# A change to a kernel

A Trainium2 kernel in raw Bass. Each change is traced through the code before it is run; then its result is given, and at the end why.

## The inputs

From the reference program:

~~~python
D_MODEL = 1024
BATCH = 1
SEQ = 256
DEPTH = 1
N_META = 16
EPS = 1e-6
BLOCK = 128
D_RNN = D_MODEL
RG_BLOCKS = 8
RG_BS = D_RNN // RG_BLOCKS
CONV_W = 4
RG_C = 8.0
MLA_HEADS = 16
Q_LORA = 384
KV_LORA = 256
QK_NOPE = 64
QK_ROPE = 32
V_DIM = 64
ROPE_BASE = 10000.0
PEER_HEADS = 8
PEER_NKEYS = 128
PEER_EXPERTS = PEER_NKEYS * PEER_NKEYS
PEER_QDIM = 256
PEER_TOPK = 16
IN_SIZES = (D_RNN, D_RNN, Q_LORA, KV_LORA, QK_ROPE, D_MODEL, D_MODEL)
IN_SPLITS = tuple(int(s) for s in np.cumsum(IN_SIZES)[:-1])
D_IN = int(sum(IN_SIZES))
DEPTH_2 = 2
N_A_LAYERS = DEPTH_2 // 2
N_B_LAYERS = DEPTH_2 - N_A_LAYERS
D_FF = ((8 * D_MODEL // 3) + 127) // 128 * 128
CONV_WIDTH = 31
HEAD_DIM = 128
N_HEADS = D_MODEL // HEAD_DIM
MOBA_BLOCK = 256
MOBA_TOPK = 3
Q_CHUNK = 32
RMS_EPS = 1e-6
LN_EPS = 1e-5
MACARON_WEIGHT = 0.5
NEG_INF = -1e30
_drawn_inputs = setup_inputs
def setup_inputs(seed=0):
    out = dict(first_inputs(seed))
    for name, value in second_inputs(seed + 1).items():
        if name != "x":
            out[name + "_2"] = value
    return out
def setup_inputs(seed=0):
    import zlib
    import numpy as np
    out = dict(_drawn_inputs(seed))
    spreads = {}
    factors = {'norm1_g': 3.36,
     'rg_ba': 8.0,
     'rg_bx': 6.246,
     'q_norm_g': 6.457,
     'kv_norm_g': 6.664,
     'final_g': 4.05,
     'ffn_norm_post_2': 3.606,
     'mix_norm_pre_2': 3.025,
     'mix_norm_post_2': 2.845,
     'conv_ln_b_2': 2.671,
     'kv_norm_2': 4.657,
     'norm2_g': 5.156,
     'conv_b_in_2': 4.89,
     'conv_b_dw_2': 3.556}
    for name, (base, spread) in spreads.items():
        noise = np.random.default_rng([zlib.crc32(name.encode()), seed]).standard_normal(out[name].shape)
        drawn = base * np.exp(spread * noise) if base else spread * noise
        out[name] = __import__('jax').numpy.asarray(drawn.astype(out[name].dtype))
    for name, factor in factors.items():
        out[name] = (out[name] * factor).astype(out[name].dtype)
    return out
~~~

## The kernel

This version passes the check below. Parts that the changes do not touch are left out, as marked.

~~~python
import numpy as np
import concourse.bass as bass
from concourse import mybir
from contextlib import ExitStack
F32 = mybir.dt.float32
F32R = mybir.dt.float32r
BF16 = mybir.dt.bfloat16
I32 = mybir.dt.int32
U32 = mybir.dt.uint32
ALU = mybir.AluOpType
AF = mybir.ActivationFunctionType
AX = mybir.AxisListType
# ... lines 13 to 96 left out
    def at(self, k, n=256):
        o = self.step * k + (8 if k else 0) + self.tokens
        return slice(o - n, o)
# ... lines 100 to 108 left out
    def wait_ge(self, sem, v):
        if self.seen.get(sem.name, 0) < v:
            self.seen[sem.name] = v
            self.e.wait_ge(sem, v)
# ... lines 113 to 119 left out
SHARED = {
# ... lines 121 to 135 left out
    "attention2_a": ("aexp", "atcp", "oh", "v2out"),
# ... lines 137 to 139 left out
class Marks:
# ... lines 141 to 146 left out
    def sig(self, kind, *key, by=1, also=None):
        name = SHARE.get(kind, kind)
        self.n[name] = self.n.get(name, 0) + by
        self.table[(kind,) + key] = (name, self.n[name])
        if also is not None:
            self.table[also] = (name, self.n[name])
        return Dry() if self.dry else self.sem(name), by
    def at(self, kind, *key):
        if self.dry:
            return Dry(), 0
        name, v = self.table[(kind,) + key]
        return self.sem(name), v
def build(nc, w, xin_d, vec_d, keys_d, cst_d, bin_d, wdw_d, out_d):
    with ExitStack() as ctx:
# ... lines 161 to 163 left out
        sig, at = M.sig, M.at
# ... lines 165 to 234 left out
        sb(p1, "skip5", [128, 40])
        OA = Input(sb(p1, "OA", [128, 2, 2112], F32R))
        Qb = [scr[:, 256 * i:256 * i + 256] for i in range(2)]
        Pb = [scr[:, 512 + 416 * i:928 + 416 * i] for i in range(3)]
        exp0 = col(1)
        lz, lw, lq, lm, ls2, ls4, bah, bxh = (col(8) for _ in range(8))
        mse1, r1 = col(3), col(3)
        e1, msk, rk = col(3), col(3), col(3)
        msq, rq = col(2), col(2)
        nmx, rsum, rinv = col(32), col(32), col(32)
        p1.close()
        pb = ExitStack()
        coefA = sb(pb, "coefA", [128, 64, 96, 4])
        pc = ExitStack()
        s12 = sb(pc, "s12", [128, 2, 16, 128])
        keys = sb(pc, "keys", [128, 256])
        iota50 = sb(pc, "iota50", [128, 50])
        tv = sb(pc, "tv", [128, 16, 16])
        iv = sb(pc, "iv", [128, 16, 16], U32)
        ivf = sb(pc, "ivf", [128, 16, 16])
        cand = sb(pc, "cand", [128, 8, 50])
        code = sb(pc, "code", [128, 8, 50])
        cv = sb(pc, "cv", [128, 8, 16])
        pos = sb(pc, "pos", [128, 8, 16], U32)
        posf = sb(pc, "posf", [128, 8, 16])
        oh = [sb(pc, "oh%d" % i, [128, 8, 50]) for i in range(2)]
        rs8 = sb(pc, "rs8", [128, 8])
        gsel = sb(pc, "gsel", [128, 2, 128])
        csel = sb(pc, "csel", [128, 2, 128])
        csi = sb(pc, "csi", [128, 256], I32)
        cs1 = sb(pc, "cs1", [128, 256], I32)
        pc.close()
        coefB = sb(pb, "coefB", [128, 64, 32, 4])
        eg = sb(pb, "eg", [128, 3, 256])
        e1T, e2T, gT = eg[:, 0, :], eg[:, 1, :], eg[:, 2, :]
        iota = sb(pb, "iota", [128, 128])
# ... lines 271 to 276 stand in the diff
        po.close()
        coef01 = [sb(pb, "coef01%d" % i, [128, 512], F32R) for i in range(2)]
        mse2, r2 = col(2), col(2)
        pb.close()
        nsm[0] = 0
        p3 = ctx.enter_context(ExitStack())
        hT = sb(p3, "hT3", [128, 8, 256])
        sb(p3, "skip6", [128, 56])
        XA = Input(sb(p3, "XA3", [128, 2, 2112], F32R))
        fg = sb(p3, "fg", [128, 8, 256])
        sg = [sb(p3, "sg%d" % i, [128, 256]) for i in range(4)]
        hd = [sb(p3, "hd%d" % i, [128, 256]) for i in range(4)]
        sq = [sb(p3, "sq%d" % i, [128, 256]) for i in range(2)]
        sq2 = [sb(p3, "sqb%d" % i, [128, 256]) for i in range(2)]
        accA = sb(p3, "accA", [128, 256])
        accB = sb(p3, "accB", [128, 256])
        dg = sb(p3, "dg", [128, 256])
        rb = sb(p3, "rb", [128, 256])
        Fraw = sb(p3, "Fraw", [128, 768])
        sb(p3, "skip7", [128, 24])
        Fh = sb(p3, "Fh", [128, 768], F32R)
        Fl = sb(p3, "Fl", [128, 768], F32R)
        sb(p3, "skip8", [128, 48])
        Ih = sb(p3, "Ih", [128, 768], F32R)
        Il = sb(p3, "Il", [128, 768], F32R)
        WF = sb(p3, "WF", [128, 3, 1024])
        binb = sb(p3, "binb", [128, 2048])
        pw = ExitStack()
        wdw = sb(pw, "wdw", [32, 1024])
        FW = sb(pw, "FW", [32, 384])
        pw.close()
        Fw = sb(p3, "Fw", [128, 768])
        sb(p3, "skipF", [128, 640])
        distf = sb(p3, "distf", [128, 384])
        dist = sb(p3, "dist", [128, 384], BF16)
        slope = sb(p3, "slope", [128, 8, 128], BF16)
# ... lines 313 to 349 left out
        FX = [XA, XB, XA, XA]
        NEXT = {"o0": ("x0", XB, "mpre", 0, "cin", AT["cin"] // 8), "oc": ("x1", XB, "fpre", 8, "f1", AT["gu1"] // 8),
# ... lines 352 to 458 left out
        def tensor_program(e):
# ... lines 460 to 475 left out
            def tell(instruction, tag):
                n = at_tile[0]
                if n % 8 == 0:
                    instruction.then_inc(*sig("unit", n // 8 - 1, also=tag))
                elif ends_result(tag):
                    instruction.then_inc(*sig("tile", n - 1, also=tag))
# ... lines 482 to 567 left out
            for k in range(2):
                wh, wl = take(("wv", k, 0), 8)
                for i, b in enumerate(vb):
# ... lines 571 to 576 left out
                    if i == 5:
                        last.then_inc(*sig("unit", at_tile[0] // 8 - 1, also=("V", 5) if k else None))
# ... lines 579 to 661 left out
                if m < 4:
                    q.wait_ge(*(at("pexp", 15), at("ptcp", 15), at("pmcp", 15), at("oal", 7))[m])
                last = mm(slot(m), ident[:, :], hT1[:, m, :], m < 4)
            for (_, k, m) in hybrid("wo", 8, range(8), KO):
                if k == KO and m >= 4:
                    q.wait_ge(*at("h1sq", m - 4))
                    q.wait_ge(*at("x2l", m - 4))
                q.wait_ge(*at("mixl", k))
                tile(slot(m), ("wo", k, m), XB.both(k), False)
            def scores(m):
                q.wait_ge(*at("qT", m))
                q.wait_ge(*at("keys"))
                for a in range(2):
                    if m % 4 == 0:
                        q.wait_ge(*(at("s12", a, m - 4) if m else (at("r2bc"), at("mixa", 7))[a]))
                    last = mm(ps[2 + a][:, (m % 4) * 128:(m % 4) * 128 + 128], qT[m % 2][:, a * 128:a * 128 + 128],
                              keys[:, (m % 2) * 128:(m % 2) * 128 + 128], m % 4 == 0)
                last.then_inc(*sig("scq", m))
            for m in range(16):
                q.wait_ge(*(at("qT", m - 2) if m >= 2 else at("mixa", 4 + m)))
                for k in range(8):
                    q.wait_ge(*at("x2l", k))
                    tile(ps[m % 2][:, 0:256], ("wq", k, m), XQ.both(k), k == 0)
                if m == 0:
                    q.wait_ge(*at("mixa", 6))
                    q.wait_ge(*at("h1acc", 7))
                    col_sums(ps[2], "n2", acc1, (0, 128))
                if m == 1:
                    spread(ps[2], "n2", r2, two)
                if m >= 1:
                    scores(m - 1)
            scores(15)
            def groups(u):
                for a in range(2):
                    if u == when["turn%d" % a]:
# ... lines 697 to 704 stand in the diff
                    pt = ps[2 + g % 2]
                    q.wait_ge(*at("onea", g))
                    q.wait_ge(*at("oneb", g))
                    if g < 2:
                        q.wait_ge(*at("turned", g))
                    else:
                        q.wait_ge(*at("gmul", g - 2))
                    for i in range(4):
                        last = mm(pt[:, 128 * i:128 * i + 128], oneA[g % 2][:, i, :], oneB[g % 2][:, i, :], i == 0)
                    last.then_inc(*sig("group", g))
            for n in range(8):
                q.wait_ge(*at("n2l", n))
            for b in range(128):
                pair, i = divmod(b, 2)
                pt = ps[pair % 2]
                groups(at_tile[0] // 8)
                if i == 0:
                    if pair < 2:
                        q.wait_ge(*at("qT", 14 + pair))
                    else:
                        q.wait_ge(*(at("times", pair - 2) if groups_by(pair - 2) else at("gelu", pair - 2)))
                for k in range(8):
                    tile(pt[:, 256 * i:256 * i + 256], ("u", k, b), XB.both(k), k == 0 and i == 0)
            for b in range(VL):
                q.wait_ge(*at("coefl", b))
                for m in range(8):
                    tile(slot(m), ("v", b, m), coef_slot(b), False)
            for m in range(8):
                for b in range(VL, 128):
                    q.wait_ge(*at("coefl", b))
                    if b == VL and m >= 4:
                        q.wait_ge(*at("x2sq", m - 4))
                    tile(slot(m), ("v", b, m), coef_slot(b), False)
            def pre_sums(name, t):
                begin()
                q.wait_ge(*at("acc", t, 7))
                col_sums(ps[5], name, accB, (0, 128))
            def gate_up(f, j, ks, a):
                X = FX[f]
                for k in ks:
                    q.wait_ge(*at("xlo", "f%d" % f, k))
                    tile(ps[GB[j % 6]][:, 256 * a:256 * a + 256], ("gu%d" % f, k, j + NF * a), X.both(k),
# ... lines 747 to 769 left out
            def ffn(f):
                gu, dn, o, X = "gu%d" % f, "dn%d" % f, "o%d" % f, FX[f]
                name = "f%d" % f
                unit([ps[GB[j]][:, 256 * a:256 * a + 256] for j in range(4) for a in range(2)],
                     [(gu, 0, m) for j in range(4) for m in (j, NF + j)], X.both(0),
# ... lines 775 to 832 left out
            def mix_out(tag, name, X, part, ko):
                for (_, k, m) in hybrid(tag, 8, range(8), ko):
                    if tag == "cout" and k == 0:
                        if m == 0:
                            unit([slot(i) for i in range(8)], [(tag, 0, i) for i in range(8)], X.both(0),
# ... lines 838 to 846 left out
                    tile(slot(m), (tag, k, m), X.both(k), k == 0 and m < 4)
# ... lines 848 to 926 left out
            def cin_all(k):
# ... lines 928 to 937 left out
                last.then_inc(*sig("unit", at_tile[0] // 8 - 1, also=("cin", k)))
            def cin_rest(m, wd, pts):
                n = 2 * wd // 128
                for k in range(8):
# ... lines 942 to 948 left out
                    if at_tile[0] % 8 == 0:
                        last.then_inc(*sig("unit", at_tile[0] // 8 - 1, also=("cinr", m) if k == 7 else None))
# ... lines 951 to 1011 left out
            for k in range(8):
                wh, wl = take(("kv", k, 0), 8)
                for a in range(2):
                    xh, xl = x_half(k, a)
                    for hf in range(2):
# ... lines 1017 to 1020 left out
                        if a == 1 and hf == 1:
                            last.then_inc(*sig("unit", at_tile[0] // 8 - 1, also=("V2", 3) if k == 7 else None))
# ... lines 1023 to 1061 left out
            mix_out("o2", "oa", XB, ("oh", "ol"), KO_ATT)
            ffn(3)
        def vector_program(e):
# ... lines 1065 to 1078 left out
            def mean_square(name, mse, sums, scale, add):
                q.wait_ge(*at("sums", name))
                if add is None:
                    e.tensor_scalar(mse, sums, scale, EPS, ALU.mult, ALU.add).then_inc(*sig("mse", name))
                else:
                    e.scalar_tensor_tensor(mse, sums, scale, add, ALU.mult, ALU.add).then_inc(*sig("mse", name))
            def log_sigmoid(p):
# ... lines 1086 to 1090 left out
                if p == 10:
                    q.wait_ge(*at("lexp"))
                    e.tensor_scalar(lw, lz, 2.0, None, ALU.add).then_inc(*sig("lseries", "w"))
# ... lines 1094 to 1101 left out
                for d in {12: (17, 15), 14: (13, 11, 9), 16: (7, 5, 3)}.get(p, ()):
                    q.wait_ge(*at("lseries", d + 2))
                    e.scalar_tensor_tensor(lq, lq, 1.0 / d, lw, ALU.add, ALU.mult).then_inc(*sig("lseries", d))
                if p == 18:
                    q.wait_ge(*at("lseries", 3))
                    e.scalar_tensor_tensor(lq, lq, 1.0, lz, ALU.add, ALU.mult).then_inc(*sig("lseries", 1))
# ... lines 1108 to 1124 left out
            def conv_inputs(p):
                for m in range(8):
# ... lines 1127 to 1131 left out
                    if p == 2 * (8 + m) + 1:
                        q.wait_ge(*at("c0", m))
                        e.scalar_tensor_tensor(c, x[:, 2:274], V("cw", 8 + m), c, ALU.mult, ALU.add).then_inc(*sig("c1", m))
                        q.wait_ge(*at("c1", m))
                        e.scalar_tensor_tensor(c, x[:, 3:275], V("cw", 16 + m), c, ALU.mult, ALU.add).then_inc(*sig("c2", m))
# ... lines 1137 to 1139 left out
            def compressed(p):
# ... lines 1141 to 1157 left out
                if p == 24:
# ... lines 1159 to 1161 left out
                    e.tensor_tensor(krep[:, :], krep[:, :], sink[:, :], ALU.add).then_inc(*sig("ksum"))
# ... lines 1163 to 1176 left out
            def gates(p):
                for n in range(8):
# ... lines 1179 to 1182 left out
                    if p == 33 + 3 * n:
                        q.wait_ge(*at("thx", n))
                        e.scalar_tensor_tensor(cT[:, n, :], tmp[4 + n % 2], 1.0, cT[:, n, :], ALU.add, ALU.mult).then_inc(*sig("input", n))
# ... lines 1186 to 1189 left out
            def recurrence(p):
                for n in range(8):
                    if p == 35 + 3 * n:
                        q.wait_ge(*at("texp", n))
                        e.scalar_tensor_tensor(sqT[:, n, :], eT[:, n, :], 1.0, thT[:, n, :], ALU.add, ALU.mult).then_inc(*sig("rec2", n))
                    if p == ROOT[n]:
                        q.wait_ge(*at("sqrt", n // 2))
                        q.wait_ge(*at("decay", n))
                        e.scalar_tensor_tensor(sqT[:, n, :], eT[:, n, :], 1.0, sqT[:, n, :], ALU.add, ALU.mult).then_inc(*sig("rec1", n))
                    if p == SCAN[n]:
                        q.wait_ge(*at("decay", n))
                        q.wait_ge(*at("gain", n))
                        e.tensor_tensor_scan(thT[:, n, :], eT[:, n, :], cT[:, n, :], 0.0, ALU.mult, ALU.add).then_inc(*sig("scan", n))
            def attention_tiles(p):
# ... lines 1204 to 1207 left out
                for h in range(16):
# ... lines 1209 to 1219 left out
                    if p == ceil4(mate_end(h)) and h >= 8:
# ... lines 1221 to 1223 left out
                        e.scalar_tensor_tensor(sigR[:, m, :], sigR[:, m, :], 1.0, ps[b2][:, 0:256], ALU.add, ALU.mult).then_inc(*sig("mate", h))
                for m in range(8):
                    if p == ceil4(522 + 2 * m):
                        q.wait_ge(*at("ao", 7, m))
                        q.wait_ge(*at("tanha", m))
                        e.scalar_tensor_tensor(sigA[:, m, :], sigA[:, m, :], 1.0, slot0(m), ALU.add, ALU.mult).then_inc(*sig("mixa", m))
# ... lines 1230 to 1232 left out
            def attention_steps(p):
                for h in range(16):
                    if p == head_at(h, HMAX):
                        pt = ps[4 * (h % 2)]
                        q.wait_ge(*at("score", h))
                        e.tensor_reduce(nmx[:, 2 * h:2 * h + 1], pt[:, 0:144], AX.X, ALU.max, negate=True)
                        e.tensor_reduce(nmx[:, 2 * h + 1:2 * h + 2], pt[:, 144:416], AX.X, ALU.max, negate=True).then_inc(*sig("hmax", h))
# ... lines 1240 to 1253 left out
                        e.scalar_tensor_tensor(XB.low(m), sigR[:, m, :], 0.5, f32(XB.high(m)), ALU.mult, ALU.subtract).then_inc(*sig("mixl", m))
            def queries(p):
                if p == 152:
                    mean_square("n2", mse2, ps[2][:, 0:2], 1.0 / D, None)
                for n in range(8):
                    if p == 156 + 2 * n:
                        q.wait_ge(*at("r2bc"))
                        e.scalar_tensor_tensor(nrm[n % 2], slot(n), V("norm2", n), gtmp[:, 256:512], ALU.mult, ALU.mult).then_inc(*sig("nrm", n))
                        q.wait_ge(*at("n2h", n))
                        e.tensor_tensor(XB.low(n), nrm[n % 2], f32(XB.high(n)), ALU.subtract).then_inc(*sig("n2l", n))
            def top16(op, key, rows):
                for i, (src, v, ix) in enumerate(rows):
                    if op == 0:
                        e.max(v[:, 0:8], src).then_inc(*sig("best", key, i))
                    if op == 1:
                        q.wait_ge(*at("best", key, i))
                        e.max_index(ix[:, 0:8], v[:, 0:8], src)
                    if op == 2:
                        e.match_replace(src, v[:, 0:8], src, NEG).then_inc(*sig("struck", key, i))
                    if op == 3:
                        q.wait_ge(*at("struck", key, i))
                        e.max(v[:, 8:16], src).then_inc(*sig("next", key, i))
                    if op == 4:
                        q.wait_ge(*at("next", key, i))
                        e.max_index(ix[:, 8:16], v[:, 8:16], src).then_inc(*sig("places", key, i))
            def pair_sums(dst, X, done):
                o = 0
                for i in range(8):
                    c = 16 // (i + 1)
                    e.tensor_tensor(dst[:, :, o:o + c], X[:, :, 1, 0:c], X[:, :, 0, i:i + 1].to_broadcast([128, 8, c]), ALU.add)
                    o += c
                e.tensor_tensor(dst[:, :, 42:50], X[:, :, 0, 8:16], X[:, :, 1, 0:1].to_broadcast([128, 8, 8]), ALU.add).then_inc(*done)
            def routing(a, s):
                gs = gsel[:, a, :].rearrange("p (h k) -> p h k", k=16)
                if s < 20:
                    g, op = divmod(s, 5)
# ... lines 1290 to 1297 stand in the diff
                    pair_sums(cand, tv[:, :, :].rearrange("p (h s) k -> p h s k", s=2), sig("cand", a))
                if s == 21:
                    Fi = ivf[:, :, :].rearrange("p (h s) k -> p h s k", s=2)
                    Ii = iv[:, :, :].rearrange("p (h s) k -> p h s k", s=2)
                    e.tensor_copy(Fi[:, :, 1, :], Ii[:, :, 1, :])
                    e.tensor_scalar(Fi[:, :, 0, :], Ii[:, :, 0, :], 128.0, None, ALU.mult).then_inc(*sig("indices", a))
                    q.wait_ge(*at("indices", a))
                    pair_sums(code, Fi, sig("code", a))
                if 22 <= s < 32:
                    g, op = divmod(s - 22, 5)
                    q.wait_ge(*at("cand", a))
                    top16(op, ("pair", a, g), [(cand[:, h, :], cv[:, h, :], pos[:, h, :]) for h in range(4 * g, 4 * g + 4)])
                if s == 32:
                    q.wait_ge(*at("places", ("pair", a, 1), 3))
                    e.tensor_tensor(gs, cv[:, :, :], cv[:, :, 0:1].to_broadcast([128, 8, 16]), ALU.subtract).then_inc(*sig("gsub", a))
                    e.tensor_copy(posf[:, :, :], pos[:, :, :]).then_inc(*sig("posf", a))
# ... lines 1314 to 1331 stand in the diff
                    e.tensor_copy(gT[:, c], pt[:, 0:128])
                    e.tensor_copy(csi[:, c], pt[:, 128:256]).then_inc(*sig("turned", a))
                    q.wait_ge(*at("turned", a))
                    e.tensor_scalar(cs1[:, c], csi[:, c], 7, None, ALU.logical_shift_right).then_inc(*sig("code1", a))
                    e.tensor_scalar(csi[:, c], csi[:, c], 127, None, ALU.bitwise_and).then_inc(*sig("code2", a))
                    q.wait_ge(*at("code1", a))
                    e.tensor_copy(e1T[:, c], cs1[:, c])
                    q.wait_ge(*at("code2", a))
                    e.tensor_copy(e2T[:, c], csi[:, c]).then_inc(*sig("experts", a))
            def softmax_end(a):
                gs = gsel[:, a, :].rearrange("p (h k) -> p h k", k=16)
                q.wait_ge(*at("gexp", a))
                e.tensor_reduce(rs8[:, :], gs, AX.X, ALU.add).then_inc(*sig("gsum", a))
                q.wait_ge(*at("gsum", a))
                e.reciprocal(rs8[:, :], rs8[:, :]).then_inc(*sig("ginv", a))
                q.wait_ge(*at("ginv", a))
                e.tensor_tensor(gs, gs, rs8[:, :].unsqueeze(2).to_broadcast([128, 8, 16]), ALU.mult).then_inc(*sig("gsel", a))
            def expert_steps(u):
                for g in range(64):
                    if u == group_at(g, 3):
                        pv, nb = ps[2 + g % 2][:, :].rearrange("p (t n) -> p n t", t=4), blocks_by(g)
                        parts = coef(0, nb)
                        q.wait_ge(*at("group", g))
                        q.wait_ge(*at("copy", g))
                        q.wait_ge(*at("gelu", nb // 2 - 1))
                        for (cf, l, h, o) in parts:
                            i = e.tensor_tensor(cf[:, g, l:h, :], pv[:, o:o + h - l, :], cf[:, g, l:h, :], ALU.mult)
                        i.then_inc(*sig("gmul", g))
                for a in range(2):
                    if u == route_at[a][32] + 2:
                        softmax_end(a)
                for b in range(0, 128, 2):
                    n = groups_by(b // 2)
                    if u == pair_taken(b // 2) and n:
                        (cf, l, h, o), = coef(b, b + 2)
# ... lines 1367 to 1375 left out
                for g in range(64):
                    if u == group_at(g, 0):
# ... lines 1378 to 1382 left out
                        e.tensor_tensor(oneA[g % 2][:, :, :], io4, e1T[:, c].unsqueeze(2).to_broadcast([128, 4, 128]), ALU.is_equal).then_inc(*sig("iseq", g))
# ... lines 1384 to 1435 left out
            def out_copy(name, m):
# ... lines 1437 to 1440 left out
                if bg is None:
                    e.tensor_scalar(fg[:, m, :], slot(m), V("mpost", go + m), None, ALU.mult).then_inc(*sig("fgv", name, m, also=("fg", name, m)))
                else:
                    e.tensor_scalar(fg[:, m, :], slot(m), V("mpost", go + m), bg, ALU.mult, ALU.add).then_inc(*sig("fgv", name, m, also=("fg", name, m)))
            def state(x, o, m):
# ... lines 1446 to 1450 left out
                e.tensor_tensor(hT[:, m, :], hT[:, m, :], sg[m % 3][:, :], ALU.add).then_inc(*sig("hnew", x, m))
            def input_low(X, g, go, stage, m):
                q.wait_ge(*at("xhi", stage, m))
                e.scalar_tensor_tensor(X.low(m), hT[:, m, :], V(g, go + m), f32(X.high(m)), ALU.mult, ALU.subtract).then_inc(*sig("xlo", stage, m))
            def output_norm(o):
                mean_square(o, mseO[o], ps[3 if o in ("oc", "oa") else 4][:, 0:2], 4.0 / D if o[1] in "0123" else 1.0 / D, ev4[o] if o[1] in "0123" else None)
                U = NEXT[o][5] + 2 if o in NEXT else NUNITS
# ... lines 1458 to 1466 left out
                x, X, g, go, stage, _ = NEXT[o]
# ... lines 1468 to 1471 left out
                e.scalar_tensor_tensor(X.high(0), sg[0][:, :], V(g, go), sg[3][:, :], ALU.mult, ALU.add).then_inc(*sig("xhi0", stage, also=("xhi", stage, 0)))
                e.tensor_tensor(hT[:, 0, :], hT[:, 0, :], sg[0][:, :], ALU.add).then_inc(*sig("hnew", x, 0))
                q.wait_ge(*at("hnew", x, 0))
                input_low(X, g, go, stage, 0)
# ... lines 1476 to 1479 left out
                input_low(X, g, go, stage, 1)
            def next_input(o, u):
                x, X, g, go, stage, U = NEXT[o]
# ... lines 1483 to 1485 left out
                if 3 <= j < 9:
                    input_low(X, g, go, stage, j - 1)
                if o == "o2" and 0 <= u - U - 7 < 8:
                    input_low(XA, "mpre", 8, "q2", u - U - 7)
            def output(o):
                for m in range(8):
# ... lines 1492 to 1494 left out
                    if m not in (0, 2, 4):
                        q.wait_ge(*at("upd", "x5", m))
                        e.tensor_tensor(hT[:, m, :], hT[:, m, :], s_, ALU.add).then_inc(*sig("final", m))
            def chunks(p, first):
                for i in (4, 0, 1, 2, 3):
# ... lines 1500 to 1503 left out
                    if p == chunk_at(i, 0) and first == (i in (0, 3, 4)):
# ... lines 1505 to 1508 left out
                        for a, (c, rr) in enumerate(cs_):
                            last = e.scalar_tensor_tensor(G[:, c], pts[a][:, wd:2 * wd], rr, binb[:, 1024 + o:1024 + o + wd], ALU.mult, ALU.add)
                        last.then_inc(*sig("gin", i))
                        for a, (c, rr) in enumerate(cs_):
                            last = e.scalar_tensor_tensor(A[:, c], pts[a][:, 0:wd], rr, binb[:, o:o + wd], ALU.mult, ALU.add)
# ... lines 1514 to 1516 left out
                    if p == chunk_at(i, 2):
                        q.wait_ge(*at("taken", i))
                        q.wait_ge(*at("ctanh", i))
                        e.scalar_tensor_tensor(U, G, 1.0, A, ALU.add, ALU.mult).then_inc(*sig("gated", i))
                    if i == 2 and p == chunk_at(i, 4):
                        q.wait_ge(*at("gateh", i))
                        e.tensor_tensor(Ul, U, f32(Uh), ALU.subtract).then_inc(*sig("gatelv", i, also=("gatel", i)))
                    if p == chunk_at(i, 6):
# ... lines 1525 to 1538 left out
                        if i == 4:
                            q.wait_ge(*at("spec", i))
                            e.tensor_tensor(Y0, Y0, p0, ALU.subtract)
                            e.tensor_tensor(Y1, Y1, p1_, ALU.add).then_inc(*sig("specpv", i, also=("specp", i)))
# ... lines 1543 to 1545 left out
            def centred(p):
# ... lines 1547 to 1552 left out
                for i in (2, 3, 4):
                    o, wd, b = CHUNKS[i][0], CHUNKS[i][1], CHUNKS[i][6]
                    if p == chunk_at(i, 10):
                        q.wait_ge(*at("back", i))
                        for k in range(wd // 128):
                            m = o // 128 + k
                            e.scalar_tensor_tensor(yb[:, m, :], ps[b][:, 256 * k:256 * k + 256], V("bdw", m), shift[:, :], ALU.add, ALU.subtract).then_inc(*sig("yc", m, also=("convy", i)))
                            if m in (5, 6):
# ... lines 1561 to 1563 left out
                                e.tensor_tensor(accR[:, :], accR[:, :] if m == 6 else yb[:, 4, :], yb[:, m, :], ALU.add).then_inc(*sig("yrest", m))
            def variance():
# ... lines 1566 to 1571 left out
                e.tensor_scalar(lns, lns, 1e-5, None, ALU.add).then_inc(*sig("lns", 2))
# ... lines 1573 to 1588 left out
            def attention2_tiles(p):
# ... lines 1590 to 1601 left out
                for h in range(8):
                    if p == head2_at(h, 7):
                        q.wait_ge(*at("oh", h))
                        e.tensor_tensor(XB.low(h), ps[AV[h]][:, 0:256], f32(XB.high(h)), ALU.subtract).then_inc(*sig("ol", h))
            def attention2_steps(p):
                for h in range(8):
                    pb_, pt = P2[h % 3], ps[h % 2]
                    c0, c1 = slice(2 * h, 2 * h + 1), slice(2 * h + 1, 2 * h + 2)
                    if p == head2_at(h, 1):
                        q.wait_ge(*at("ascore", h))
                        e.tensor_reduce(nm2[:, c0], pt[:, 0:128], AX.X, ALU.max, negate=True)
                        e.tensor_reduce(nm2[:, c1], pt[:, 128:384], AX.X, ALU.max, negate=True).then_inc(*sig("amax", h))
                    if p == head2_at(h, 3):
                        q.wait_ge(*at("aexp", h))
                        e.reciprocal(ri2[:, 2 * h:2 * h + 2], rs2[:, 2 * h:2 * h + 2]).then_inc(*sig("ainv", h))
                        if h == 7:
                            q.wait_ge(*at("ainv", h))
                            e.tensor_tensor(pb_[:, 0:128], pb_[:, 0:128], ri2[:, c0].to_broadcast([128, 128]), ALU.mult)
                            e.tensor_tensor(pb_[:, 128:384], pb_[:, 128:384], ri2[:, c1].to_broadcast([128, 256]), ALU.mult).then_inc(*sig("amulv", h, also=("amul", h)))
# ... lines 1621 to 1731 left out
        def scalar_program(e):
# ... lines 1733 to 1899 left out
                        q.wait_ge(*at("nrm", n))
                        q.wait_ge(*at("wo", 7, 7))
                        e.activation(XB.high(n), nrm[n % 2], AF.Copy).then_inc(*sig("n2h", n))
            def expert_results(u):
                for b in range(0, 128, 2):
                    if u != pair_taken(b // 2):
                        continue
                    n, (cf, l, h, o) = groups_by(b // 2), coef(b, b + 2)[0]
                    pv = ps[b // 2 % 2][:, :].rearrange("p (b g f) -> p b g f", b=2, f=4)
                    q.wait_ge(*at("u", 7, b + 1))
                    if b >= 96:
                        q.wait_ge(*at("experts", 1))
                    if n < 64:
                        e.activation(cf[:, n:64, l, :], pv[:, 0, n:64, :], AF.Gelu_apprx_tanh)
                        last = e.activation(cf[:, n:64, l + 1, :], pv[:, 1, n:64, :], AF.Gelu_apprx_tanh)
                    if n:
                        last = e.activation(pv[:, :, 0:n, :], pv[:, :, 0:n, :], AF.Gelu_apprx_tanh)
                    last.then_inc(*sig("gelu", b // 2))
            def group_taken(u):
                for g in range(64):
                    if u == group_at(g, 3):
                        pv = ps[2 + g % 2][:, :].rearrange("p (t n) -> p n t", t=4)
                        q.wait_ge(*at("group", g))
                        for (cf, l, h, o) in coef(blocks_by(g), 128):
                            last = e.activation(cf[:, g, l:h, :], pv[:, o:o + h - l, :], AF.Copy)
                        last.then_inc(*sig("copy", g))
            def expert_steps(u):
                for g in range(64):
                    if u == group_at(g, 1):
                        B = oneB[g % 2][:, :, :]
                        q.wait_ge(*at("bsub", g))
                        e.activation(B, B, AF.Square).then_inc(*sig("bsq", g))
                        q.wait_ge(*at("bsq", g))
                        e.activation(B, B, AF.Relu, scale=-1.0, bias=ones[:, 0:1]).then_inc(*sig("oneb", g))
                for a in range(2):
                    for c in range(1, 14, 2):
# ... lines 1936 to 1942 stand in the diff
                        gs = gsel[:, a, :].rearrange("p (h k) -> p h k", k=16)
                        q.wait_ge(*at("gsub", a))
                        e.activation(gs, gs, AF.Exp).then_inc(*sig("gexp", a))
            def coef_high(b):
                (cf, l, h, o), = coef(b, b + 1)
                xh = coef_slot(b)[:, 0].rearrange("p (g f) -> p g f", f=4)
                q.wait_ge(*at("gmul", 63))
                if groups_by(b // 2):
                    q.wait_ge(*at("times", b // 2))
                q.wait_ge(*(at("group", 63) if b < 2 else at("u", 7, 127) if b < 9 else at("v", b - 7, 7)))
                e.activation(xh, cf[:, :, l, :], AF.Copy).then_inc(*sig("coefh", b))
            def state_squares(name, acc_, sqs, src, m, done):
                if m >= 3:
                    q.wait_ge(*at("acc", name, m - 2))
                e.activation((sqs[m % 2] if m else acc_)[:, :], src, AF.Square).then_inc(*done)
            def ffn(f, p):
                G0, D0 = AT["gu%d" % f] // 8, AT["dn%d" % f]
                name, o = "f%d" % f, "o%d" % f
                def results():
                    if p == 2 * G0 + 24 and f == 0:
                        q.wait_ge(*at("F"))
                        e.activation(Fh[:, :], Fraw[:, :], AF.Copy).then_inc(*sig("Fh"))
                    for i in range(3):
                        if p == 2 * G0 + 32 + 8 * i and f == 0:
                            for hf in range(2):
                                q.wait_ge(*at("tapmm", i, hf))
                                e.activation(WF[:, i, 512 * hf:512 * hf + 512], ps[5 + hf][:, :], AF.Copy).then_inc(*sig("taps", i, hf))
                    for m in range(8):
                        if p == ceil4(D0 + 32 + 18 * (m + 1)):
                            out_square(o, (("dn%d" % f), NF - 1, m), m, 7, {})
                            if m < 7:
                                out_copy(m)
                def out_copy(m):
                    e.activation(fg[:, m, :], slot(m), AF.Copy, scale=V("fpost", 8 * f + m)).then_inc(*sig("fg", o, m))
                def steps():
                    for j in range(NF):
# ... lines 1979 to 1998 left out
            def output_norm(o):
# ... lines 2000 to 2002 left out
                if o in NEXT:
                    x, X, g, go, stage, _ = NEXT[o]
# ... lines 2005 to 2010 left out
            def input_high(o, m):
                x, X, g, go, stage, _ = NEXT[o]
                q.wait_ge(*at("hnew", x, m))
                e.activation(X.high(m), hT[:, m, :], AF.Copy, scale=V(g, go + m)).then_inc(*sig("xhi", stage, m))
# ... lines 2015 to 2025 left out
            def chunks(p):
                for i, (o, wd, _, _, _, _, b) in enumerate(CHUNKS):
# ... lines 2028 to 2039 left out
                    if i < 2 and p == chunk_at(i, 10):
                        q.wait_ge(*at("back", i))
                        for k in range(wd // 128):
                            m = o // 128 + k
                            e.activation(yb[:, m, :], ps[b][:, 256 * k:256 * k + 256], AF.Identity, bias=V("bdw", m)).then_inc(*sig("yb", m, also=("convy", i)))
# ... lines 2045 to 2066 left out
            def attention2_results(p):
                for h in range(8):
                    if p == head2_at(h, 7):
                        q.wait_ge(*at("apv", h))
                        e.activation(XB.high(h), ps[AV[h]][:, 0:256], AF.Copy).then_inc(*sig("oh", h))
# ... lines 2072 to 2188 left out
        def gpsimd_program(e):
# ... lines 2190 to 2194 left out
            def add_square(acc_, t, of, done, before):
# ... lines 2196 to 2198 left out
                e.tensor_tensor(acc_, acc_, t, ALU.add).then_inc(*done)
            def front(p):
# ... lines 2201 to 2209 left out
                for n in (3, 5):
                    if p in range(50 if n == 3 else 58, 58 if n == 3 else 66, 2):
# ... lines 2212 to 2216 left out
                        e.tensor_copy(dst[:, b0:b0 + 2, :], krep[rows, :].unsqueeze(1).to_broadcast([64, 2, 272])).then_inc(*sig("krepc", n, b0, also=("krep",)))
                        q.wait_ge(*at("krepc", n, b0))
                for m in range(8):
                    if p == 2 * (8 + m) + 2:
                        q.wait_ge(*at("c2", m))
                        q.wait_ge(*at("c3", m))
                        e.tensor_tensor(cT[:, m, :], cT[:, m, :], tmp[m % 2], ALU.add).then_inc(*sig("conv", m))
# ... lines 2224 to 2229 left out
            def attention(p):
                for m in range(8):
                    if p == 143 + m and m:
                        add_square(acc1[:, 0:256], tmp[m % 2][:, 0:256], at("h1sq", m), sig("h1acc", m), at("h1acc", m - 1) if m > 1 else None)
                for n in range(8):
                    if p == ROOT[n]:
                        q.wait_ge(*at("rec1", n))
                        q.wait_ge(*at("input", n))
                        e.tensor_tensor(cT[:, n, :], cT[:, n, :], sqT[:, n, :], ALU.mult).then_inc(*sig("gain", n))
                    if p == REC[n] + 7:
                        q.wait_ge(*at("scan", n))
                        q.wait_ge(*at("rgelu", n // 2))
                        e.tensor_tensor(eT[:, n, 0:256], thT[:, n, 16:272], grT[:, n, :], ALU.mult).then_inc(*sig("yout", n))
                    if p == YLOW[n]:
                        q.wait_ge(*at("yinh", n))
                        e.tensor_tensor(XB.low(n), eT[:, n, 0:256], f32(XB.high(n)), ALU.subtract).then_inc(*sig("yinl", n))
                for h in range(16):
                    if p == head_at(h, HMUL):
                        pb_ = Pb[h % 3]
                        q.wait_ge(*at("rinv", h))
                        q.wait_ge(*at("mzero"))
                        if h >= 4:
                            q.wait_ge(*at("pmtr", h - h % 2 - 3))
                        meta = pb_[:, 0:288].rearrange("p (a n) -> p a n", a=2)[:, :, 0:16]
                        e.tensor_tensor(PP[h // 2 % 2][:, :, 32 * (h % 2):32 * (h % 2) + 16], meta, rinv[:, 2 * h:2 * h + 2].unsqueeze(2).to_broadcast([128, 2, 16]), ALU.mult)
                        e.tensor_tensor(pb_[:, 16:144], pb_[:, 16:144], rinv[:, 2 * h:2 * h + 1].to_broadcast([128, 128]), ALU.mult)
                        e.tensor_tensor(pb_[:, 160:416], pb_[:, 160:416], rinv[:, 2 * h + 1:2 * h + 2].to_broadcast([128, 256]), ALU.mult).then_inc(*sig("pmul", h))
                for m in range(8):
                    if p == ceil4(522 + 2 * m):
                        q.wait_ge(*at("mixa", m))
                        q.wait_ge(*at("mate", 8 + m))
                        e.tensor_tensor(sigR[:, m, :], sigR[:, m, :], sigA[:, m, :], ALU.add).then_inc(*sig("mix", m))
            def experts(u):
                for g in range(64):
                    c = slice(4 * g, 4 * g + 4)
                    if u == group_at(g, 1):
                        q.wait_ge(*at("iseq", g))
                        e.tensor_tensor(oneA[g % 2][:, :, :], oneA[g % 2][:, :, :], gT[:, c].unsqueeze(2).to_broadcast([128, 4, 128]), ALU.mult).then_inc(*sig("onea", g))
# ... lines 2268 to 2274 stand in the diff
                    c = slice(4 * g, 4 * g + 4)
                    if u == group_at(g, 0):
                        q.wait_ge(*at("experts", 1))
                        q.wait_ge(*at("iota"))
                        if g >= 2:
                            q.wait_ge(*at("group", g - 2))
                        e.tensor_tensor(oneB[g % 2][:, :, :], io4, e2T[:, c].unsqueeze(2).to_broadcast([128, 4, 128]), ALU.subtract).then_inc(*sig("bsub", g))
            def output_norm(o):
                inv_root(o, rO[o], mseO[o])
                if o in NEXT:
                    for m in (1, 2):
                        state_sum(o, m)
            def state_sum(o, m):
                x = NEXT[o][0]
                add_square(accB[:, :], sq2[m % 2][:, :], at("hsq", x, m), sig("acc", x, m), at("acc", x, m - 1) if m > 1 else None)
            def output_sum(o, m, pooled):
                if 0 < m < pooled:
                    add_square(accA[:, :], sq[m % 2][:, :], at("osq", o, m), sig("oacc", o, m, also=("osum", o)), at("oacc", o, m - 1) if m > 1 else None)
            def chunks(p):
                for i, (o, wd, _, _, _, _, _) in enumerate(CHUNKS):
                    j = i % 2
                    U, Uh, Ul, Yf = uf[j][:, 0:2 * wd], uh[j][:, 0:2 * wd], ul[j][:, 0:2 * wd], Y[j][:, 0:3 * wd]
                    if i < 2 and p == chunk_at(i, 4):
                        q.wait_ge(*at("gateh", i))
                        e.tensor_tensor(Ul, U, f32(Uh), ALU.subtract).then_inc(*sig("gatel", i))
                    if p == chunk_at(i, 6) and i < 4:
                        q.wait_ge(*at("spec", i))
                        e.tensor_tensor(Yf[:, 0:wd], Yf[:, 0:wd], prod[0][:, 0:wd], ALU.subtract)
                        e.tensor_tensor(Yf[:, wd:2 * wd], Yf[:, wd:2 * wd], prod[1][:, 0:wd], ALU.add).then_inc(*sig("specp", i))
                    if p == chunk_at(i, 10):
                        for m in range(o // 128, (o + wd) // 128):
                            if 0 < m < 4:
                                q.wait_ge(*at("yb", m))
                                if m > 1:
                                    q.wait_ge(*at("yacc", m - 1))
                                e.tensor_tensor(accY[:, :], accY[:, :] if m > 1 else yb[:, 0, :], yb[:, m, :], ALU.add).then_inc(*sig("yacc", m))
            def first_squares(ms):
                qs = [x[:, 256 - 256 * i:512 - 256 * i] for i in range(2) for x in (*aa, *gg)]
                for m in ms:
# ... lines 2314 to 2316 left out
                    e.tensor_tensor(qs[m], qs[m - 1], qs[m], ALU.add).then_inc(*sig("ysq2", m))
# ... lines 2318 to 2373 left out
            for m in (0, 2, 4):
                q.wait_ge(*at("upd", "x5", m))
                e.tensor_tensor(hT[:, m, :], hT[:, m, :], (sg + hd)[m][:, :], ALU.add).then_inc(*sig("finalp", m))
# ... lines 2377 to 2584 left out
~~~

## The check

Each version is built for the chip and then run in the instruction-level simulator with its race detector on. The run must end, and the outputs must be finite and agree with the reference within bounds. A version can fail by a data race, a semaphore race, a deadlock, NaN or inf, wrong values, a read of memory that it has not written, or a refusal by the build. The simulator fills memory that was never written with NaN and refuses most reads of bytes that still belong to an earlier tile.

## Change 1, to the kernel above

~~~diff
--- before.py
+++ after.py
@@ -271,6 +271,7 @@
         po = ExitStack()
         oneA = [sb(po, "oneA%d" % i, [128, 4, 128]) for i in range(2)]
         oneB = [sb(po, "oneB%d" % i, [128, 4, 128]) for i in range(2)]
+        picks = oh + [a[:, :, :].rearrange("p a b -> p (a b)")[:, 0:400].rearrange("p (k n) -> p k n", n=50) for a in oneA]
         nrm = [a[:, 0:2, :].rearrange("p a b -> p (a b)") for a in oneA]
         qT = [oneB[0][:, 2 * i:2 * i + 2, :].rearrange("p a b -> p (a b)") for i in range(2)]
         gtmp = oneB[1][:, :, :].rearrange("p a b -> p (a b)")
@@ -697,8 +698,8 @@
                         q.wait_ge(*at("s12", a, 12))
                         q.wait_ge(*at("gsel", a))
                         e.transpose(ps[2 + a][:, 0:128], gsel[:, a, :], ident[:, :])
-                        q.wait_ge(*at("csel", a, 14))
-                        q.wait_ge(*at("csel", a, 15))
+                        for c in (13, 14, 15):
+                            q.wait_ge(*at("csel", a, c))
                         e.transpose(ps[2 + a][:, 128:256], csel[:, a, :], ident[:, :]).then_inc(*sig("turn", a))
                 g = u - group_at(0, 2)
                 if 0 <= g < 64:
@@ -1290,8 +1291,8 @@
                     if op == 0:
                         q.wait_ge(*at("s12", a, 12))
                         if a:
-                            q.wait_ge(*at("csel", 0, 14))
-                            q.wait_ge(*at("csel", 0, 15))
+                            for c in (13, 14, 15):
+                                q.wait_ge(*at("csel", 0, c))
                     top16(op, ("key", a, g), [(s12[:, a, r, :], tv[:, r, :], iv[:, r, :]) for r in range(4 * g, 4 * g + 4)])
                 if s == 20:
                     q.wait_ge(*at("places", ("key", a, 3), 3))
@@ -1314,18 +1315,18 @@
                 if FIND <= s < TURN:
                     c = s - FIND
                     if c < 16:
-                        h, k, o = c // 2, 8 * (c % 2), oh[c % 2]
+                        h, k, o = c // 2, 8 * (c % 2), picks[c % 4]
                         q.wait_ge(*at("posf", a))
                         q.wait_ge(*at("iota50"))
-                        if c >= 2:
-                            q.wait_ge(*at("csel", a, c - 2))
+                        if c >= 4:
+                            q.wait_ge(*at("csel", a, c - 4))
                         elif a:
-                            q.wait_ge(*at("csel", 0, 14 + c))
+                            q.wait_ge(*at("csel", 0, 12 + c))
                         e.tensor_tensor(o[:, :, :], iota50[:, :].unsqueeze(1).to_broadcast([128, 8, 50]),
                                         posf[:, h, k:k + 8].unsqueeze(2).to_broadcast([128, 8, 50]), ALU.is_equal).then_inc(*sig("onehot", a, c))
                     if c % 2 == 1 or c == 16:
                         q.wait_ge(*at("picked", a, c - 1))
-                        e.tensor_reduce(csel[:, a, 8 * c - 8:8 * c], oh[(c - 1) % 2][:, :, :], AX.X, ALU.add).then_inc(*sig("cselv", a, c - 1, also=("csel", a, c - 1)))
+                        e.tensor_reduce(csel[:, a, 8 * c - 8:8 * c], picks[(c - 1) % 4][:, :, :], AX.X, ALU.add).then_inc(*sig("cselv", a, c - 1, also=("csel", a, c - 1)))
                 if s == TURN:
                     pt, c = ps[2 + a], slice(128 * a, 128 * a + 128)
                     q.wait_ge(*at("turn", a))
@@ -1936,7 +1937,7 @@
                         if u == route_at[a][FIND + c + 1]:
                             q.wait_ge(*at("picked", a, c))
                             for k in range(8):
-                                o = oh[1][:, k, :]
+                                o = picks[c % 4][:, k, :]
                                 last = e.activation(o, o, AF.Copy, accum_out=csel[:, a, 8 * c + k:8 * c + k + 1])
                             last.then_inc(*sig("csela", a, c, also=("csel", a, c)))
                     if u == route_at[a][32] + 1:
@@ -2268,7 +2269,7 @@
                 for a in range(2):
                     for c in range(16):
                         if u == route_at[a][FIND + c]:
-                            o = oh[c % 2]
+                            o = picks[c % 4]
                             q.wait_ge(*at("onehot", a, c))
                             e.tensor_tensor(o[:, :, :], o[:, :, :], code[:, c // 2, :].unsqueeze(1).to_broadcast([128, 8, 50]), ALU.mult).then_inc(*sig("picked", a, c))
                 for g in range(64):
~~~

### Trace

1. Hunks in order.
 - Allocation: adds `picks`, four views. `picks[0]`, `picks[1]` are `oh[0]`, `oh[1]`. `picks[2]`, `picks[3]` are floats 0 to 399 of `oneA[0]`, `oneA[1]`, seen as [128, 8, 50].
 - Tensor `groups`: before the csel transpose, waits on csel 13, 14, 15 instead of 14, 15.
 - Vector `routing`, op 0 with a = 1: waits on csel(0, 13), (0, 14), (0, 15).
 - Vector find steps: the one-hot goes to `picks[c % 4]` and waits on csel c-4, or on csel(0, 12 + c) for a = 1 and c < 4. The reduction reads `picks[(c - 1) % 4]`.
 - Scalar: odd c up to 13 read and write `picks[c % 4]`.
 - GpSimd: multiplies in place in `picks[c % 4]`.

2. Shapes. `oneA[i]` is [128, 4, 128], so 512 contiguous floats per partition. The slice 0:400 splits into 8 runs of 50. `o[:, k, :]` spans floats 50k to 50k+49, ending at 399. All of it is F32 in SBUF, which Vector, Scalar and GpSimd can each read and write. No allocation is added, so the space total is unchanged.

3. Do all engines choose the same buffer for a given c? At c = 2, Vector writes picks[2], GpSimd multiplies picks[2], and Vector reduces at c = 3 with (3-1) % 4 = 2. At c = 7, Vector and GpSimd use picks[3], and Scalar uses picks[3]. At c = 13 all three use picks[1]. At c = 15, picks[3] is written, and the reduction at c = 16 reads 15 % 4 = 3. The indices agree.

4. Who increments csel c? Scalar's loop `for c in range(1, 14, 2)` gives 1, 3, ..., 13 under `csela`. Vector gives 0, 2, ..., 14 (at odd c) and 15 (at c == 16) under `cselv`. Each semaphore has one engine behind it, and `also=("csel", a, c)` maps each key to its own counter. No wait mixes the two.

5. Reuse within one half. One-hot 4 on picks[0] waits for csel 0 (Vector's reduction, itself behind `picked` 0). One-hot 5 on picks[1] waits for csel 1, attached to Scalar's k = 7 activation. Scalar runs its eight activations in strict FIFO, and the increment sits on the last. One-hot 11 on picks[3] waits for csel 7, and one-hot 15 waits for csel 11. One-hot 14 on picks[2] waits for csel 10. Every write follows the last reader four trips back, and the GpSimd product precedes that reader through `picked`.

6. Crossing from a = 0 to a = 1. The last users are 12 on picks[0], 13 on picks[1], 14 on picks[2] and 15 on picks[3]. The waits for c = 0, 1, 2, 3 are 12, 13, 14, 15. The `elif a` branch now covers four values because the first condition is `c >= 4`. This closes by the line `q.wait_ge(*at("csel", 0, 12 + c))`.

7. What did the removed distance-2 waits give elsewhere? Formerly one-hot 15 waited on csel 13, so Vector's csel 15 implied Scalar's 13. Now it implies only 11. The tensor transpose reads columns 104 to 111 of `csel`, produced by Scalar's 13. Is that still ordered? The hunk adds 13 to the transpose's waits, and lower odd ones follow from the same `csela` counter. Evens and 15 follow from `cselv`. The data is complete before `csel[:, a, :]` is read.

8. `code` and `posf` in the second half. Vector rewrites `code` at s = 21 for a = 1, while GpSimd reads it for `picked` 0..15 of a = 0. Program order alone does not order the Q7 cores, but each product increments `picked`. Each even product and 15 was waited on by Vector's reductions. Odd 1 to 13 were waited on by Scalar, whose csel 13 Vector now awaits at op 0. `posf` is read by Vector itself, last by one-hot 15, and Vector has waited on the `picked` 15 that follows it.

9. Later tenants of the `oh` bytes. `pc` holds 8186 floats: 4096+256+50+768+800+384+800+8+512+512. `coefB` has 8192 and starts where `pc` started. `oneA` lies beyond `coefB`, `eg` and `iota`, so it does not overlap `code`, `posf` or `csel`. Scalar writes blocks from 96 only after `experts` 1, which follows `turn` 1 and therefore csel(1, 13).

10. Can `nrm` still be live? `nrm[i]` is floats 0 to 255 of `oneA[i]`. Its last readers are Scalar's `n2h` 7 and Vector's `n2l` 7. Vector waits on `n2h` n before `n2l` n, so Scalar's read is ordered ahead of anything later on Vector. The first new write is one-hot 2 of a = 0, past the 20 key steps and `cand` work. The `nrm` steps of `queries` run at p = 156 to 170. The table `route_at` is left out, so its relation to p is not visible. The tensor stream starts `u` tiles only after all `n2l`, and the routing steps are counted in the same units as those tiles.

11. Floats 256 to 399 of `oneA` were not part of `nrm`. Could an earlier-phase tenant be read late? One-hot 2 stands behind s12(0, 12), which stands behind `scq` 15. The tensor queue has by then finished every attention, `wo` and `wq` product, since matmuls complete in order. The wq tiles wait on `x2l` and the scores on `mixa`. This leaves no printed reader of the first phase afterwards. Neighbouring `oneB` already hosts `qT` and `gtmp` during this phase.

12. Handover to the groups. `iseq` 0 on Vector writes all of `oneA[0]`, and GpSimd multiplies it after `iseq`. The last pick in picks[2] is c = 14, and in picks[3] c = 15, both read by Vector. Scalar's last there is c = 11, awaited by one-hot 15. Vector then passes `turn` 1, computes `e1T`, and only afterwards can form a useful `iseq`. The GpSimd products 14 and 15 were awaited by the reductions. The unprinted waits of `iseq` need add nothing for these bytes. `oneB` is untouched by picks.

13. Could the new waits close a cycle? Csel(0, 13) is issued by Scalar at step FIND + 14, needing only `picked` 13. Vector reaches a = 1 op 0 after csel(0, 15) at FIND + 16 anyway, so Scalar's step lies earlier. Relaxed c-4 waits remove edges. No new cycle is visible.

14. Every word is written before it is read: the one-hot writes all 400 floats, then product, then sum. Arithmetic is unchanged, so values match.

15. Weighing. No fault is found. The riskiest access is one-hot 2 into `oneA[0]`, covered for `nrm` by `q.wait_ge(*at("n2h", n))` before `n2l`, and for older tenants by the s12(0, 12) chain. The remaining doubt is the unprinted schedule table. The forecast is a pass.

Verdict before the run: it passes the check (chance of passing: 88 in 100).

### Result

The version passed the check. It also gave the right result on a Trainium2 chip.

## Why change 1 passed

A near version failed with a data race:

~~~text
RaceCondition: Single-core race (core 0)
READ(csel) without proper synchronization with prior op WRITE(csel) which is Activation instruction #437, but this READ is only synchronized with Activation instructions through #436.
Prior Instruction I-19799 : ACT Activation wait:S[s_picked]>=14 out=[dt.float32@oh1_set:[[400, 128], [1, 50]], dt.float32@csel_set+104:[[256, 128], [1, 1]]] in=[dt.float32@oh1_set:[[400, 128], [1, 50]], 0, 1, 0] func=ActivationFunctionType.Copy 
[cut]
~~~

From that version to this one:

~~~diff
--- before.py
+++ after.py
@@ -699,6 +699,6 @@
                         q.wait_ge(*at("gsel", a))
                         e.transpose(ps[2 + a][:, 0:128], gsel[:, a, :], ident[:, :])
-                        q.wait_ge(*at("csel", a, 14))
-                        q.wait_ge(*at("csel", a, 15))
+                        for c in (13, 14, 15):
+                            q.wait_ge(*at("csel", a, c))
                         e.transpose(ps[2 + a][:, 128:256], csel[:, a, :], ident[:, :]).then_inc(*sig("turn", a))
                 g = u - group_at(0, 2)
@@ -1292,6 +1292,6 @@
                         q.wait_ge(*at("s12", a, 12))
                         if a:
-                            q.wait_ge(*at("csel", 0, 14))
-                            q.wait_ge(*at("csel", 0, 15))
+                            for c in (13, 14, 15):
+                                q.wait_ge(*at("csel", 0, c))
                     top16(op, ("key", a, g), [(s12[:, a, r, :], tv[:, r, :], iv[:, r, :]) for r in range(4 * g, 4 * g + 4)])
                 if s == 20:
~~~

The weak point is column group 13 of `csel`. Scalar writes it and Tensor reads it in `e.transpose(ps[2 + a][:, 128:256], csel[:, a, :], ident[:, :])`. In the kernel before the change, one-hot 15 waited for `csel` c-2 = 13, so Vector's `csel` 15 also implied Scalar's 13. With four buffers, one-hot 15 waits only for c-4 = 11, and that cover is gone. The added `for c in (13, 14, 15):` in the transpose's waits restores it. Waiting for 13 also covers the lower odd groups, which are earlier counts of the same Scalar chain. The even groups and 15 come from Vector.

The near version lacked that wait. Its message names an ACT write at `csel_set+104`, which is 8·13 with a = 0, `oh1_set` as the buffer (13 % 4 = 1), and `s_picked` >= 14, the fourteenth product. The read was synchronized only through #436, not #437. The message does not print the reader. It is likely the transpose for a = 0, the only printed read of `csel`.

The rule, from the code and the message: a wait covers a write only if the awaited increments come after it. The second hunk adds the same wait before the a = 1 key steps; no run isolates it.

The trace in hindsight. The forecast was right. Step 7 decided it: it found the lost implication from 15 to 13 and the wait that replaces it, and the near run confirms exactly that.

Step 10 has one false detail, "Its last readers are Scalar's `n2h` 7 and Vector's `n2l` 7": with `nrm[n % 2]`, that holds for `nrm[1]`; `nrm[0]`, the bytes of one-hot 2, is last read at n = 6. The other counts hold, the 8186 floats of step 9 included.

Steps 10, 11, 12 and 13 rested partly on left-out lines: `route_at`, the `s12` copies, the `iseq` waits and the first-phase tenants. The pass settles these doubts for the simulator; the right chip result is one observation, not proof of every order.

To carry over. When a buffer rotation is deepened and a reuse wait moves from c-2 to c-4, list every later reader that relied on the old wait to cover another engine's last write, and check that its waits still cover that write.
